# A change to a kernel

A Trainium2 kernel in Tile. Each change is traced through the code before it is run; then its result is given, and at the end why.

## The inputs

From the reference program:

~~~python
D_MODEL = 1024
BATCH = 1
SEQ = 1024
DEPTH = 1
D_MIX = 2 * D_MODEL
SSD_WIDTH = D_MIX // 2
SSD_HEAD_DIM = 64
SSD_HEADS = SSD_WIDTH // SSD_HEAD_DIM
SSD_GROUPS = 2
SSD_HPG = SSD_HEADS // SSD_GROUPS
SSD_STATE = 128
CONV_WIDTH = 4
RET_WIDTH = D_MIX - SSD_WIDTH
RET_HEADS = 8
RET_V_DIM = RET_WIDTH // RET_HEADS
RET_QK_DIM = RET_V_DIM // 2
CHUNK = 128
D_FF = -(-8 * D_MODEL // (3 * 256)) * 256
ROPE_BASE = 10000.0
EPS = 1e-6
DT_MIN = 0.001
DT_MAX = 0.1
BC_WIDTH = SSD_GROUPS * SSD_STATE
CONV_CH = SSD_WIDTH + 2 * BC_WIDTH
QK_WIDTH = RET_HEADS * RET_QK_DIM
PROJ_SIZES = [SSD_WIDTH, CONV_CH, SSD_HEADS, QK_WIDTH, QK_WIDTH, RET_WIDTH, RET_WIDTH]
PROJ_SPLITS = [int(s) for s in np.cumsum(PROJ_SIZES)[:-1]]
D_PROJ = sum(PROJ_SIZES)
kernel_name = "hybrid_ssd_retention_parallel_heads"
_first_inputs = setup_inputs
_narrow_inputs = setup_inputs
~~~

The reference program's inputs, by name, type and shape:

~~~text
x: float32 [1, 1024, 1024]
norm1_w: float32 [1, 1024]
w_in: float32 [1, 1024, 5648]
conv_w: float32 [1, 4, 1536]
conv_b: float32 [1, 1536]
dt_bias: float32 [1, 16]
a_log: float32 [1, 16]
d_skip: float32 [1, 16]
ssd_norm_w: float32 [1, 1024]
ret_norm_w: float32 [1, 1024]
w_out: float32 [1, 2048, 1024]
norm2_w: float32 [1, 1024]
w_gate: float32 [1, 1024, 2816]
w_up: float32 [1, 1024, 2816]
w_down: float32 [1, 2816, 1024]
final_norm_w: float32 [1024]
~~~

## The kernel

This version passes the check below. Parts that the changes do not touch are left out, as marked.

~~~python
from contextlib import ExitStack
import numpy as np
import concourse.bass as bass
import concourse.tile as tile
from concourse import mybir
from concourse._compat import with_exitstack
F32 = mybir.dt.float32
F32R = mybir.dt.float32r
I32 = mybir.dt.int32
AF = mybir.ActivationFunctionType
ALU = mybir.AluOpType
PSUM = bass.MemoryType.PSUM
DRAM = bass.MemoryType.DRAM
P = 128
DM = 1024
SEQ = 1024
TH = 512
NT = TH // P
DFF = 2816
NF = DFF // P
SH, SP_, SG = 16, 64, 2
RH, RD = 8, 64
EPS = 1e-6
C_Z, C_X, C_DT, C_Q, C_K, C_V, C_G = 0, 1024, 2560, 2576, 3088, 3600, 4624
NXB = 12
_o = np.cumsum([0, 128, 128, 128, RH * 128, 8 * 32, 8 * 32, RH, RH, 4])
K_ID, K_TRI, K_SUF, K_RM, K_COS, K_SIN, K_QD, K_KD, K_GC, K_N = [int(v) for v in _o]
# ... lines 28 to 49 left out
_CONST = _constants()
@with_exitstack
def block_kernel(ctx: ExitStack, tc: tile.TileContext, x, norm1_w, w_in, conv_w, conv_b,
# ... lines 53 to 55 left out
    x, w_in, conv_w, w_out = x[0], w_in[0], conv_w[0], w_out[0]
    w_gate, w_up, w_down, out = w_gate[0], w_up[0], w_down[0], out[0]
    sb = ctx.enter_context(tc.tile_pool(name="sb", bufs=1))
    psum = ctx.enter_context(tc.tile_pool(name="psum", bufs=1, space=PSUM))
    dram = ctx.enter_context(tc.tile_pool(name="dram", bufs=1, space=DRAM))
    uid = [0]
    def T(shape, tag, dt=F32, bufs=1):
        uid[0] += 1
        return sb.tile(list(shape), dt, tag=tag, name=f"{tag}_{uid[0]}", bufs=bufs)
    def bank(tag):
        uid[0] += 1
        return psum.tile([P, 512], F32, tag=tag, name=f"{tag}_{uid[0]}", bufs={"L": 5, "M": 3}[tag])
    def dt_(shape, tag, dt=F32):
        return dram.tile(list(shape), dt, tag=tag, name=tag)
    tt, stt, ts = nc.vector.tensor_tensor, nc.vector.scalar_tensor_tensor, nc.vector.tensor_scalar
    act = nc.scalar.activation
    kc = T([P, K_N], "kc")
    rows1 = T([8, P], "rows1")
    rows = T([84, P], "rows")
    nc.scalar.dma_start(kc[:, :K_RM], consts[:, :K_RM])
    nc.scalar.dma_start(rows1, norm1_w[0].rearrange("(k p) -> k p", p=P))
    for r0, n, src in ((0, 8, norm2_w[0].rearrange("(k p) -> k p", p=P)),
                       (8, 48, conv_w.rearrange("j (k p) -> (j k) p", p=P)),
                       (56, 12, conv_b[0].rearrange("(k p) -> k p", p=P)),
                       (68, 8, ret_norm_w[0].rearrange("(k p) -> k p", p=P)),
                       (76, 8, ssd_norm_w[0].rearrange("(k p) -> k p", p=P))):
        nc.gpsimd.dma_start(rows[r0:r0 + n, :], src)
    ident = kc[:, K_ID:K_ID + P]
    tri = kc[:, K_TRI:K_TRI + P]
    hb = T([P, 3 * SH], "hb")
    ones = T([P, P], "ones")
    nc.gpsimd.memset(ones, 1.0)
    def use_small():
        act(hb[:, SH:2 * SH], hb[:, SH:2 * SH], AF.Exp)
        ts(hb[:, SH:2 * SH], hb[:, SH:2 * SH], -1.0, None, op0=ALU.mult)
    def load_small():
        nc.sync.dma_start(kc[:, K_RM:], consts[:, K_RM:])
        for j, src in enumerate((dt_bias, a_log, d_skip)):
            nc.gpsimd.dma_start(hb[:, j * SH:(j + 1) * SH], src[0].partition_broadcast(P))
    dtb = hb[:, 0:SH]
    aneg = hb[:, SH:2 * SH]
    dsk = hb[:, 2 * SH:3 * SH]
    cols = T([P, 92], "cols")
    def make_cols(first):
        b = bank("M")
        src, n, o = (rows1, 8, 0) if first else (rows, 84, 8)
        tc.keep_in_program_order(nc.tensor.transpose(b[:, :n], src, ident[:n, :n]))
        for lo, hi, f in ((0, 8, 1.0),) if first else ((0, 8, 1.0), (8, 76, 0.5), (76, 84, 1.0)):
            act(cols[:, o + lo:o + hi], b[:, lo:hi], AF.Copy, scale=f)
    halo = T([P, NXB, 3], "halo")
    nc.gpsimd.memset(halo, 0.0)
    S = T([P, SG, 512], "S")
    RS = T([P, 4, P], "RS")
    zD = [[dt_([P, DM], f"zD{h}{c}") for c in range(NT)] for h in range(2)]
    vD = [[dt_([P, DM], f"vD{h}{c}") for c in range(NT)] for h in range(2)]
    gD = [[dt_([P, DM], f"gD{h}{c}") for c in range(NT)] for h in range(2)]
    mixD = [[dt_([8, P, TH], f"mixD{h}{s}") for s in range(2)] for h in range(2)]
    rD = [dt_([NT * SH, P], f"rD{h}") for h in range(2)]
    x2D = [[dt_([P, DM], f"x2D{h}{c}") for c in range(NT)] for h in range(2)]
    PRIO = 400
    HT = [f"h{k}" for k in range(8)]
    WS = [f"m{k}" for k in range(6, 14)]
    def mm(o, a, b, start=True, stop=True):
        tc.keep_in_program_order(nc.tensor.matmul(o, a, b, start=start, stop=stop))
    def tr(o, a):
        tc.keep_in_program_order(nc.tensor.transpose(o, a, ident))
    def copy(o, a):
        act(o, a, AF.Copy)
    def rsqrt(dst, src, scale, eps, n):
        w = T([P, 3, 16], "nw", bufs=3)
        v, t, i = w[:, 0, :n], w[:, 1, :n], w[:, 2, :n]
        ts(v, src, scale, eps, op0=ALU.mult, op1=ALU.add)
        ts(i.bitcast(I32), v.bitcast(I32), 1, None, op0=ALU.logical_shift_right)
        ts(dst.bitcast(I32), i.bitcast(I32), -1.0, 1597463007.0, op0=ALU.mult, op1=ALU.add)
        ts(v, v, -0.5, None, op0=ALU.mult)
        for _ in range(3):
            tt(t, dst, v, op=ALU.mult)
            tt(t, t, dst, op=ALU.mult)
            stt(dst, t, 1.5, dst, op0=ALU.add, op1=ALU.mult)
    def split(pair, src):
        act(pair[:, 0], src, AF.Copy)
        tt(pair[:, 1], src, pair[:, 0].bitcast(F32), op=ALU.subtract)
    def sumsq(dst, src):
        act(T([P, 512], "u", bufs=2), src, AF.Square, accum_out=dst)
    steps = []
    newest = {}
    hooks = {}
    def at(i, f):
        hooks.setdefault(i, []).append(f)
    def spread(fs, a, b):
        lo, hi = fs[0][0], fs[-1][0]
        for c, f in fs:
            at(a + int((b - a) * (c - lo) / (hi - lo)), f)
    class Block:
        def __init__(self, cm, lhs, srcs, begin, extra=None, pool="L", hold=None):
            self.cm, self.lhs, self.srcs, self.begin, self.extra = cm, lhs, srcs, begin, extra
            self.n = sum(n for _, _, n in srcs)
            self.K = srcs[0][0].shape[0] // P
            self.pool, self.hold = pool, hold
            self.first = len(steps)
            self.raw, self.pair = {}, {}
            steps.extend((self, k) for k in range(self.K))
            self.last = len(steps) - 1
        def load(self, k):
            raw = T([P, 512], "wr", bufs=5)
            o = 0
            for w, c0, n in self.srcs:
                nc.sync.dma_start(raw[:, o:o + n], w[k * P:(k + 1) * P, c0:c0 + n])
                o += n
            self.raw[k] = raw
        def divide(self, k):
            raw, n = self.raw.pop(k), self.n
            if self.hold and k >= self.K - 8:
                pair = T([P, 2, 512], self.hold[k - self.K + 8], F32R)
            else:
                pair = T([P, 2, 512], "wp", F32R, bufs=3)
            newest["act"] = act(pair[:, 0, :n], raw[:, :n], AF.Copy).ins
            newest["dve"] = tt(pair[:, 1, :n], raw[:, :n], pair[:, 0, :n].bitcast(F32),
                               op=ALU.subtract).ins
            self.pair[k] = pair
            if self.extra is not None:
                self.extra(k)
        def three(self, ps, j, k, wp):
            n, a = self.n, self.lhs()[k]
            s = slice(j * P, (j + 1) * P)
            st, sp = k == 0, k == self.K - 1
            if self.cm:
                mm(ps, wp[:, 0, s], a[:, 0, :], st, False)
                mm(ps, wp[:, 0, s], a[:, 1, :], False, False)
                mm(ps, wp[:, 1, s], a[:, 0, :], False, sp)
            else:
                mm(ps[:, :n], a[:, 0, s], wp[:, 0, :n], st, False)
                mm(ps[:, :n], a[:, 0, s], wp[:, 1, :n], False, False)
                mm(ps[:, :n], a[:, 1, s], wp[:, 0, :n], False, sp)
        def run(self, k):
            if k == 0:
                self.evac = self.begin(self)
                self.ps = [bank(self.pool) if self.pool else next(any_bank) for _ in range(4)]
            k0 = self.K - 8
            if self.hold and k >= k0:
                j, q = divmod(k - k0, 2)
                for kk in range(k0 + 4 * q, k0 + 4 * q + 4):
                    self.three(self.ps[j], j, kk, self.pair[kk])
                if q:
                    with tc.high_priority(PRIO):
# ... lines 201 to 208 left out
    def banks():
        while True:
            for t in "LLLLLMMM":
                yield bank(t)
    any_bank = banks()
    def ahead(i):
        n = i + 3
        for b, k in steps[i:i + 9]:
            if b.hold:
                g = b.last - 7
                if g - 3 <= i <= b.last:
                    n = max(n, min(b.last + 1, g + 2 * (i - g + 3)))
        return min(n, len(steps))
# ... lines 222 to 238 left out
    def norm_pieces(get, wcol, tags, res):
        st = {}
        def scale():
            xt, ssq = get()
            rs = T([P, NT], "rs", bufs=2)
# ... lines 244 to 248 left out
        def one(k):
            def f():
                b = bank("M")
                for t in range(NT):
                    tr(b[:, t * P:(t + 1) * P], st["x"][t][:, k * P:(k + 1) * P])
                hp = T([P, 2, TH], tags[k], F32R)
                w = cols[:, wcol + k:wcol + k + 1]
                act(hp[:, 0, :], b, AF.Copy, scale=w)
                stt(hp[:, 1, :], b, w, hp[:, 0, :].bitcast(F32), op0=ALU.mult, op1=ALU.subtract)
                res.append(hp)
            return f
        return scale, [one(k) for k in range(8)]
    def load_x(h):
        xt = []
        ssq = T([P, NT, 2], "ssq2", bufs=2)
        for t in range(NT):
            a = T([P, DM], f"x{t}")
            nc.sync.dma_start(a, x[h * TH + t * P:h * TH + (t + 1) * P, :])
            for b in range(2):
                sumsq(ssq[:, t, b:b + 1], a[:, b * 512:(b + 1) * 512])
            xt.append(a)
        return xt, ssq
    H = [{"hT": []}, {"hT": []}]
    def xbc_block(h, b):
        d = H[h]
        def conv(c, u, dst):
            def f():
                w = [cols[:, 16 + q * NXB + c:16 + q * NXB + c + 1] for q in range(4)]
                act(dst, u[:, 3:], AF.Identity, scale=w[3], bias=cols[:, 64 + c:65 + c])
                for q in range(3):
                    stt(dst, u[:, q:q + TH], w[q], dst, op0=ALU.mult, op1=ALU.add)
                t = T([P, TH], "u", bufs=2)
                act(t, dst, AF.Tanh)
                stt(dst, t, 1.0, dst, op0=ALU.add, op1=ALU.mult)
            return f
        def begin(blk):
            d.setdefault("xbc", [])
            d["xbc"] += [T([P, 2, TH], f"m{2 * b}"), T([P, 2, TH], f"m{2 * b + 1}")]
            us = {}
            def evac(j, ps):
                c = 4 * b + j
                if j % 2 == 0:
                    us[j // 2] = T([P, 2, TH + 3], f"m{14 + j // 2}")
                u = us[j // 2][:, j % 2, :]
                nc.gpsimd.tensor_copy(u[:, :3], halo[:, c, :])
                copy(u[:, 3:], ps[j])
                if h == 0:
                    nc.gpsimd.tensor_copy(halo[:, c, :], u[:, TH:])
                at(blk.last + 1 + 2 * j, conv(c, u, d["xbc"][c // 2][:, c % 2, :]))
            return evac
        return Block(True, lambda: d["hT"], [(w_in, C_X + 512 * b, 512)], begin)
    def spill_block(h, c0, b, dst, hold=None):
        def begin(blk):
            st = {}
            def evac(t, ps):
                if t % 2 == 0:
                    st[t // 2] = T([P, 2, 512], f"x{6 + t // 2}")
                s = st[t // 2][:, t % 2, :]
                copy(s, ps[t])
                nc.sync.dma_start(dst[t][:, b * 512:(b + 1) * 512], s)
            return evac
        return Block(False, lambda: H[h]["hT"], [(w_in, c0 + 512 * b, 512)], begin, hold=hold)
    def qk_block(h, b):
        d = H[h]
        c0, n = ((C_DT, 272), (C_Q + 256, 384), (C_K + 128, 384))[b]
        q0, nq, k0, nk = ((0, 4, 0, 0), (4, 4, 0, 2), (0, 0, 2, 6))[b]
        nh = nq + nk
        np_, p0 = nh // 2, (0, 2, 5)[b]
        def v(a):
            return a.rearrange("p (h j d) -> p h j d", j=2, d=32)
        def begin(blk):
            if b == 0:
                d["qk"] = T([P, 8, TH], "qk")
                d["ktok"] = T([P, NT, RH * RD], "ktok")
                d["dtr"] = T([P, NT, SH], "dtr", bufs=2)
            ev, rr = {}, {}
            def rope(t):
                def f():
                    g = h * NT + t
                    ab = T([P, 2, 512], f"m{14 + t % 2}")
                    A, B = ab[:, 0, :nh * RD], ab[:, 1, :nh * RD]
                    r = rr[t] = ev[t // 2][:, t % 2, :]
                    def bc(k):
                        return kc[:, k + 32 * g:k + 32 * g + 32].unsqueeze(1).unsqueeze(1) \
                            .to_broadcast([P, nh, 2, 32])
                    en = v(r[:, :nh * RD])
                    tt(v(A), en, bc(K_COS), op=ALU.mult)
                    tt(v(B), en, bc(K_SIN), op=ALU.mult)
                    ro = v(r[:, :nh * RD])
                    tt(ro[:, :, 0, :], v(A)[:, :, 0, :], v(B)[:, :, 1, :], op=ALU.subtract)
                    tt(ro[:, :, 1, :], v(B)[:, :, 0, :], v(A)[:, :, 1, :], op=ALU.add)
                    if nk:
                        nc.gpsimd.tensor_tensor(
                            d["ktok"][:, t, k0 * RD:(k0 + nk) * RD].rearrange(
                                "p (h d) -> p h d", d=RD),
                            r[:, nq * RD:nh * RD].rearrange("p (h d) -> p h d", d=RD),
                            kc[:, K_KD + k0:K_KD + k0 + nk].unsqueeze(2).to_broadcast([P, nk, RD]),
                            op=ALU.mult)
                return f
            def turn(t):
                def f():
                    m = bank("M")
                    for j in range(np_):
                        tr(m[:, j * P:(j + 1) * P], rr[t][:, j * P:(j + 1) * P])
                    act(d["qk"][:, p0:p0 + np_, t * P:(t + 1) * P],
                        m[:, :np_ * P].rearrange("p (j q) -> p j q", q=P), AF.Copy)
                return f
            def evac(t, pss):
                ps = pss[t]
                o = 16 if b == 0 else 0
                if b == 0:
                    tt(d["dtr"][:, t, :], ps[:, :SH], dtb, op=ALU.add)
                if t % 2 == 0:
                    ev[t // 2] = T([P, 2, 512], f"x{6 + t // 2}")
                e = ev[t // 2][:, t % 2, :]
                if nq:
                    tt(e[:, :nq * RD].rearrange("p (h d) -> p h d", d=RD),
                       ps[:, o:o + nq * RD].rearrange("p (h d) -> p h d", d=RD),
                       kc[:, K_QD + q0:K_QD + q0 + nq].unsqueeze(2).to_broadcast([P, nq, RD]),
                       op=ALU.mult)
                if nk:
                    act(e[:, nq * RD:nh * RD], ps[:, o + nq * RD:o + nh * RD], AF.Copy)
                at(blk.last + (1, 2, 4, 5)[t], rope(t))
                at(blk.last + (4, 5, 7, 7)[t], turn(t))
            return evac
        return Block(False, lambda: d["hT"], [(w_in, c0, n)], begin)
    def dt_stage(h):
        d = H[h]
        n = NT * SH
        w = T([P, 7, n], "dtw")
        xr = d["dtr"].rearrange("p c h -> p (c h)")
        u, s, s2, q, dA = (w[:, j, :] for j in range(5))
        dt, dte = w[:, 5, :], w[:, 6, :]
        act(u, xr, AF.Abs)
        act(u, u, AF.Exp, scale=-1.0)
        ts(s, u, 2.0, None, op0=ALU.add)
        nc.vector.reciprocal(s, s)
        tt(s, s, u, op=ALU.mult)
        tt(s2, s, s, op=ALU.mult)
        ts(q, s2, 1.0 / 17, None, op0=ALU.mult)
        for m in (15, 13, 11, 9, 7, 5, 3):
            stt(q, q, 1.0 / m, s2, op0=ALU.add, op1=ALU.mult)
        stt(q, q, 1.0, s, op0=ALU.add, op1=ALU.mult)
        ts(u, xr, 0.0, None, op0=ALU.max)
        stt(dt, q, 2.0, u, op0=ALU.mult, op1=ALU.add)
        tt(dA.rearrange("p (c h) -> p c h", h=SH), dt.rearrange("p (c h) -> p c h", h=SH),
           aneg.unsqueeze(1).to_broadcast([P, NT, SH]), op=ALU.mult)
        d["dt"], d["dte"], d["dA"] = dt, dte, dA
    def cs_stage(h):
        d = H[h]
        n = NT * SH
        dA = d["dA"]
        b = bank("M")
        mm(b[:, 0:n], tri, dA)
        mm(b[:, n:2 * n], kc[:, K_SUF:K_SUF + P], dA)
        mm(b[:, 2 * n:3 * n], ones, dA)
        mm(b[:n, 3 * n:3 * n + P], dA, tri)
        a = T([n, P], "at")
        nc.vector.tensor_copy(a, b[:n, 3 * n:3 * n + P])
        nc.sync.dma_start(rD[h], a)
        ex = T([P, 4, n], "ex", bufs=2)
        nc.vector.tensor_copy(ex[:, 0, :], b[:, :n])
        act(ex[:, 1:4, :], b[:, :3 * n].rearrange("p (j n) -> p j n", n=n), AF.Exp)
        tt(d["dte"], d["dt"], ex[:, 2, :], op=ALU.mult)
        d["ex"] = ex
    def hbc(a, c, g, n=SP_):
        o = c * SH + g * 8
        return a[:, o:o + 8].unsqueeze(2).to_broadcast([P, 8, n])
    def v8(a, n=SP_):
        return a.rearrange("p (h d) -> p h d", d=n)
    def ring(tags):
        i = [0]
        def W(shape):
            i[0] += 1
            return T(shape, tags[(i[0] - 1) % len(tags)])
        return W
    def ssd_pieces(h, W):
        d = H[h]
        st = {}
        def s0(c, g):
            def f():
                r0 = c * SH + g * 8
                E = st["E", c, g] = W([P, 8, P])
                nc.sync.dma_start(E, rD[h][r0:r0 + 8, :].partition_broadcast(P))
                if g == 0:
                    z = T([P, DM], f"x{4 + c % 2}")
                    nc.sync.dma_start(z, zD[h][c])
                    tz = W([P, DM])
                    act(tz, z, AF.Tanh, scale=0.5)
                    stt(z, tz, 1.0, z, op0=ALU.add, op1=ALU.mult)
                    st[c] = z, T([P, 2], "ss", bufs=2)
            return f
        def s1(c, g):
            def f():
                ex, xbc = d["ex"], d["xbc"]
                cs = slice(c * P, (c + 1) * P)
                r0 = c * SH + g * 8
                E = st.pop(("E", c, g))
                bT, cT = xbc[4][:, g, cs], xbc[5][:, g, cs]
                bc = bank("M")
                tr(bc[:, :P], bT)
                mm(bc[:, P:2 * P], bT, cT)
                b2 = W([P, 1024])
                btok, cbm, xdte = b2[:, 0:P], b2[:, P:2 * P], b2[:, 512:1024]
                act(btok, bc[:, :P], AF.Copy)
                tt(cbm, bc[:, P:2 * P], tri, op=ALU.mult)
                xp = bank("M")
                for j in range(4):
                    ch = 4 * g + j
                    tr(xp[:, j * P:(j + 1) * P], xbc[ch // 2][:, ch % 2, cs])
                xw = W([P, 2, 512])
                xd, xdt = xw[:, 0, :], xw[:, 1, :]
                tt(v8(xdt), v8(xp), hbc(d["dt"], c, g), op=ALU.mult)
                for q in range(8):
                    hs = slice(q * SP_, (q + 1) * SP_)
                    act(xdte[:, hs], xp[:, hs], AF.Copy, scale=d["dte"][:, r0 + q:r0 + q + 1])
                    act(xd[:, hs], xp[:, hs], AF.Copy, scale=dsk[:, 8 * g + q:8 * g + q + 1])
                for q in range(8):
                    ts(E[:, q, :], E[:, q, :], ex[:, 0, r0 + q:r0 + q + 1], 0.0,
                       op0=ALU.subtract, op1=ALU.min)
                act(E, E, AF.Exp)
                tt(E, E, cbm.unsqueeze(1).to_broadcast([P, 8, P]), op=ALU.mult)
                st[c, g] = E, btok, xdte, xd, xdt, cT
            return f
        def s2(c, g):
            def f():
                ex = d["ex"]
                z, ss = st[c]
                E, btok, xdte, xd, xdt, cT = st.pop((c, g))
                first = h == 0 and c == 0
                yp = bank("M")
                for q in range(8):
                    mm(yp[:, q * SP_:(q + 1) * SP_], E[:, q, :], xdt[:, q * SP_:(q + 1) * SP_])
                y = T([P, 512], "u", bufs=2)
                if first:
                    tt(y, yp, xd, op=ALU.add)
                else:
                    yo = bank("M")
                    mm(yo, cT, S[:, g, :])
                    tt(v8(y), v8(yo), hbc(ex[:, 1, :], c, g), op=ALU.mult)
                    tt(y, yp, y, op=ALU.add)
                    tt(y, y, xd, op=ALU.add)
                zg = z[:, g * 512:(g + 1) * 512]
                tt(zg, y, zg, op=ALU.mult)
                act(y, zg, AF.Square, accum_out=ss[:, g:g + 1])
                if not (h == 1 and c == NT - 1):
                    sp = bank("M")
                    mm(sp, btok, xdte)
                    if first:
                        nc.vector.tensor_copy(S[:, g, :], sp)
                    else:
                        tt(v8(S[:, g, :]), v8(S[:, g, :]), hbc(ex[:, 3, :], c, g), op=ALU.mult)
                        tt(S[:, g, :], S[:, g, :], sp, op=ALU.add)
                if g == 1:
                    rs = T([P, 2], "rs2", bufs=2)
                    rsqrt(rs, ss, 1.0 / 512, 4 * EPS, 2)
                    for q in range(SG):
                        zq = z[:, q * 512:(q + 1) * 512]
                        ts(zq, zq, rs[:, q:q + 1], None, op0=ALU.mult)
            return f
        def s3(c):
            def f():
                z, _ = st.pop(c)
                o = W([P, 8, P])
                for g in range(SG):
                    m = bank("M")
                    for j in range(4):
                        i = 4 * g + j
                        tr(m[:, j * P:(j + 1) * P], z[:, i * P:(i + 1) * P])
                    act(o[:, 4 * g:4 * g + 4, :], m.rearrange("p (j q) -> p j q", q=P), AF.Copy)
                nc.sync.dma_start(mixD[h][0][:, :, c * P:(c + 1) * P].rearrange("j p q -> p j q"),
                                  o)
            return f
        o = []
        for c in range(NT):
            o += [(c - 0.2, s0(c, 0)), (c, s1(c, 0)), (c + 0.05, s0(c, 1)), (c + 0.27, s1(c, 1)),
                  (c + 0.5, s2(c, 0)), (c + 0.78, s2(c, 1)), (c + 1.4, s3(c))]
        return sorted(o, key=lambda q: q[0])
    def ret_pieces(h, W):
        d = H[h]
        st = {}
        def r1(c):
            def f():
                qk = d["qk"]
                cs = slice(c * P, (c + 1) * P)
                v = T([P, DM], f"x{2 * (c % 2)}")
                nc.sync.dma_start(v, vD[h][c])
                gr = T([P, DM], f"x{2 * (c % 2) + 1}")
                nc.sync.dma_start(gr, gD[h][c])
                gate = W([P, DM])
                act(gate, gr, AF.Tanh, scale=0.5)
                stt(gate, gate, 1.0, gr, op0=ALU.add, op1=ALU.mult)
                sc = W([P, RH, P])
                for b in range(2):
                    m = bank("M")
                    r = slice(64 * b, 64 * b + 64)
                    for j in range(4):
                        mm(m[:, j * P:(j + 1) * P], qk[r, 4 + j, cs], qk[r, j, cs])
                    tt(sc[:, 4 * b:4 * b + 4, :].rearrange("p j q -> p (j q)"), m,
                       kc[:, K_RM + 512 * b:K_RM + 512 * (b + 1)], op=ALU.mult)
                st[c] = v, gate, sc
            return f
        def r2(c):
            def f():
                qk, ktok = d["qk"], d["ktok"]
                cs = slice(c * P, (c + 1) * P)
                first = h == 0 and c == 0
                v, gate, sc = st.pop(c)
                yn = W([P, RH, P])
                bs = T([P, RH, 6], "bs", bufs=2)
                for b in range(2):
                    m = bank("M")
                    r = slice(64 * b, 64 * b + 64)
                    for j in range(4):
                        q = 2 * j + b
                        o = m[:, j * P:(j + 1) * P]
                        mm(o, sc[:, 4 * b + j, :], v[:, q * P:(q + 1) * P], True, first)
                        if not first:
                            mm(o, qk[r, j, cs], RS[r, j, :], False, True)
                    yb = yn.rearrange("p (j b) q -> p j b q", b=2)[:, :, b, :]
                    act(yb, m.rearrange("p (j q) -> p j q", q=P), AF.Copy)
                if not (h == 1 and c == NT - 1):
                    sp = bank("M")
                    for q in range(RH):
                        r = slice(64 * (q % 2), 64 * (q % 2) + 64)
                        mm(sp[r, (q // 2) * P:(q // 2 + 1) * P],
                           ktok[:, c, q * RD:(q + 1) * RD], v[:, q * P:(q + 1) * P])
                    if first:
                        nc.vector.tensor_copy(RS.rearrange("p j q -> p (j q)"), sp)
                    else:
                        for p in range(4):
                            stt(RS[:, p, :], RS[:, p, :], kc[:, K_GC + p:K_GC + p + 1],
                                sp[:, p * P:(p + 1) * P], op0=ALU.mult, op1=ALU.add)
                for q in range(RH):
                    nc.vector.bn_stats(out=bs[:, q, :], in_=yn[:, q, :])
                mv = T([P, 4, RH], "mv", bufs=2)
                mu, va, dd, rs = (mv[:, j, :] for j in range(4))
                tt(mu, bs[:, :, 1], bs[:, :, 4], op=ALU.add)
                ts(mu, mu, 0.5, None, op0=ALU.mult)
                tt(dd, bs[:, :, 1], bs[:, :, 4], op=ALU.subtract)
                tt(dd, dd, dd, op=ALU.mult)
                tt(va, bs[:, :, 2], bs[:, :, 5], op=ALU.add)
                ts(va, va, 1.0 / P, None, op0=ALU.mult)
                stt(va, dd, 0.25, va, op0=ALU.mult, op1=ALU.add)
                rsqrt(rs, va, 1.0, EPS, RH)
                for q in range(RH):
                    ts(yn[:, q, :], yn[:, q, :], mu[:, q:q + 1], rs[:, q:q + 1],
                       op0=ALU.subtract, op1=ALU.mult)
                yf = yn.rearrange("p j q -> p (j q)")
                tt(yf, yf, gate, op=ALU.mult)
                st[c] = yn
            return f
        def r3(c):
            def f():
                yn = st.pop(c)
                o = W([P, 8, P])
                for b in range(2):
                    m = bank("M")
                    for j in range(4):
                        tr(m[:, j * P:(j + 1) * P], yn[:, 4 * b + j, :])
                    act(o[:, 4 * b:4 * b + 4, :], m.rearrange("p (j q) -> p j q", q=P), AF.Copy)
                nc.sync.dma_start(mixD[h][1][:, :, c * P:(c + 1) * P].rearrange("j p q -> p j q"),
                                  o)
            return f
        o = []
        for c in range(NT):
            o += [(c, r1(c)), (c + 0.35, r2(c)), (c + 1.15, r3(c))]
        return sorted(o, key=lambda q: q[0])
    def out_blocks(h):
        d = H[h]
        def extra(k):
            raw = T([P, 512], "wr", bufs=5)
            nc.sync.dma_start(raw, mixD[h][k // 8][k % 8])
            pair = T([P, 2, TH], f"m{k}", F32R)
            w = cols[:, 84 + k:85 + k] if k < 8 else cols[:, 68 + k:69 + k]
            act(pair[:, 0], raw, AF.Copy, scale=w)
            stt(pair[:, 1], raw, w, pair[:, 0].bitcast(F32), op0=ALU.mult, op1=ALU.subtract)
            d.setdefault("mix", []).append(pair)
        def begin(b):
            def f(blk):
                cs = slice(b * 512, (b + 1) * 512)
                if b == 0:
                    d["x2"] = [T([P, DM], f"x{4 * (1 - h) + t}") for t in range(NT)]
                    d["ssq"] = T([P, NT, 2], "ssq2", bufs=2)
                    for t in range(NT):
                        nc.sync.dma_start(d["x2"][t], x[h * TH + t * P:h * TH + (t + 1) * P, :])
                def evac(t, ps):
                    xr = d["x2"][t]
                    tt(xr[:, cs], ps[t], xr[:, cs], op=ALU.add)
                    nc.sync.dma_start(x2D[h][t][:, cs], xr[:, cs])
                    sumsq(d["ssq"][:, t, b:b + 1], xr[:, cs])
                return evac
            return f
        for b in range(2):
            yield Block(False, lambda: d["mix"], [(w_out, b * 512, 512)], begin(b),
                        extra if b == 0 else None)
    def gate_up_block(h, b):
        d = H[h]
        def begin(blk):
            if b == 0:
                d["aT"] = [T([P, 2, TH], f"m{k}", F32R) for k in range(16)]
                q1 = T([P, 4, 2, TH], "qk", F32R)
                q2 = T([P, 2, 2, TH], "ktok", F32R)
                d["aT"] += [q1[:, k] for k in range(4)] + [q2[:, k] for k in range(2)]
            def evac(j, ps):
                if j < 2:
                    return
                f = 2 * b + j - 2
                g, u = ps[j - 2], ps[j]
                if j == 2:
                    t = T([P, 2, TH], "S")
                    t, a = t[:, 0, :], t[:, 1, :]
                else:
                    t, a = T([P, TH], "u", bufs=2), T([P, TH], "u", bufs=2)
                act(t, g, AF.Tanh, scale=0.5)
                stt(t, t, 1.0, g, op0=ALU.add, op1=ALU.mult)
                stt(a, u, 0.5, t, op0=ALU.mult, op1=ALU.mult)
                split(d["aT"][f], a)
            return evac
        return Block(True, lambda: d["hT2"], [(w_gate, 256 * b, 256), (w_up, 256 * b, 256)], begin,
                     pool=None)
    def down_block(h, b):
        d = H[h]
        def begin(blk):
            cs = slice(b * 512, (b + 1) * 512)
            if b == 0:
                d["x3"] = [T([P, DM], f"x{4 * (1 - h) + t}") for t in range(NT)]
                d["ssq3"] = T([P, NT, 2], "fq", bufs=2)
                for t in range(NT):
                    nc.sync.dma_start(d["x3"][t], x2D[h][t])
            def evac(t, ps):
                xr, ssq = d["x3"][t], d["ssq3"]
                tt(xr[:, cs], ps[t], xr[:, cs], op=ALU.add)
                sumsq(ssq[:, t, b:b + 1], xr[:, cs])
                if b == 1:
                    s = T([P, 2], "fs", bufs=4)
                    tt(s[:, 0:1], ssq[:, t, 0:1], ssq[:, t, 1:2], op=ALU.add)
                    rsqrt(s[:, 1:2], s[:, 0:1], 1.0 / DM, EPS, 1)
                    stt(xr, xr, s[:, 1:2], wbf[0], op0=ALU.mult, op1=ALU.mult)
                    nc.sync.dma_start(out[h * TH + t * P:h * TH + (t + 1) * P, :], xr)
            return evac
        return Block(False, lambda: d["aT"], [(w_down, b * 512, 512)], begin,
                     hold=HT if h == 1 and b == 1 else None)
    wbf = []
    def in_blocks(h):
        m = {"z0": lambda: spill_block(h, C_Z, 0, zD[h], [f"m{k}" for k in range(8)]
                                       if h == 0 else None),
             "z1": lambda: spill_block(h, C_Z, 1, zD[h])}
        for b in range(3):
            m[f"c{b}"] = lambda b=b: xbc_block(h, b)
            m[f"q{b}"] = lambda b=b: qk_block(h, b)
        for b in range(2):
            m[f"v{b}"] = lambda b=b: spill_block(h, C_V, b, vD[h])
            m[f"g{b}"] = lambda b=b: spill_block(h, C_G, b, gD[h])
        order = ("z0 q0 c0 q1 c1 q2 c2 z1 v0 v1 g0 g1", "z0 c0 z1 c1 c2 q0 q1 v0 q2 v1 g0 g1")[h]
        return {n: m[n]() for n in order.split()}
    for h in range(2):
        H[h]["I"] = in_blocks(h)
    for h in range(2):
        H[h]["O"] = list(out_blocks(h))
    for h in range(2):
        d = H[h]
        d["GU"] = [gate_up_block(h, b) for b in range(NF // 2)]
        d["D"] = [down_block(h, b) for b in range(2)]
    A0 = H[0]["I"]["z0"]
    xin = [T([P, DM], f"x{t}") for t in range(NT)]
    H[0]["hT"] += [T([P, 2, TH], HT[k], F32R) for k in range(8)]
    def first_load(t):
        nc.sync.dma_start(xin[t], x[t * P:(t + 1) * P, :])
    def first_norm(t):
        q = T([P, 4], "fs", bufs=4)
        for b in range(2):
            sumsq(q[:, b:b + 1], xin[t][:, b * 512:(b + 1) * 512])
        tt(q[:, 2:3], q[:, 0:1], q[:, 1:2], op=ALU.add)
        rsqrt(q[:, 3:4], q[:, 2:3], 1.0 / DM, EPS, 1)
        ts(xin[t], xin[t], q[:, 3:4], None, op0=ALU.mult)
    def first_turn(t):
        for g in range(2):
            b = bank("M")
            for j in range(4):
                k = 4 * g + j
                tr(b[:, j * P:(j + 1) * P], xin[t][:, k * P:(k + 1) * P])
            for j in range(4):
                k = 4 * g + j
                hp = H[0]["hT"][k][:, :, t * P:(t + 1) * P]
                w, o = cols[:, k:k + 1], b[:, j * P:(j + 1) * P]
                act(hp[:, 0, :], o, AF.Copy, scale=w)
                stt(hp[:, 1, :], o, w, hp[:, 0, :].bitcast(F32), op0=ALU.mult, op1=ALU.subtract)
    first_load(0)
    for k in range(2):
        A0.load(k)
    first_load(1)
    for k in range(2, 4):
        A0.load(k)
    for t in (2, 3):
        first_load(t)
    issued[0] = 4
    first_norm(0)
    make_cols(True)
    first_turn(0)
    load_small()
    def late_small():
        with tc.issue_after(newest["act"]), tc.issue_after(newest["dve"]):
            use_small()
            make_cols(False)
    at(12, late_small)
    for t in range(1, NT):
        at(2 * t - 2, lambda t=t: first_norm(t))
        at(2 * t - 1, lambda t=t: first_turn(t))
    I0, I1 = H[0]["I"], H[1]["I"]
    s0 = I0["z1"].first
    at(s0 + 1, lambda: dt_stage(0))
    at(s0 + 6, lambda: cs_stage(0))
    spread(ssd_pieces(0, ring(WS)), s0 + 8, I0["g1"].last - 2)
    s1 = I1["q1"].first
    at(s1 + 1, lambda: dt_stage(1))
    at(s1 + 6, lambda: cs_stage(1))
    spread(ssd_pieces(1, ring(WS)), s1 + 8, I1["g1"].last - 2)
    got = {}
    def ld():
        got["x"] = load_x(1)
    at(I0["g0"].first, ld)
    scale, ks = norm_pieces(lambda: got["x"], 0, HT, H[1]["hT"])
    at(I0["g1"].first - 1, scale)
    for k in range(8):
        at(I0["g1"].first + k + (k < 7), ks[k])
    spread(ret_pieces(0, ring(WS)), I1["z0"].first + 2, I1["q0"].last - 1)
    spread(ret_pieces(1, ring(HT)), H[0]["O"][0].first + 2, H[0]["O"][1].last - 2)
    for h in range(2):
        d = H[h]
        d["hT2"] = []
        scale, ks = norm_pieces(lambda d=d: (d["x2"], d["ssq"]), 8, HT, d["hT2"])
        s0 = (H[1]["O"][0] if h == 0 else H[0]["D"][0]).first
        at(s0 + 2, scale)
        for k in range(8):
            at(s0 + 5 + 2 * k, ks[k])
    def load_final():
        wbf.append(T([P, DM], "wb0"))
        nc.gpsimd.dma_start(wbf[0], final_norm_w.partition_broadcast(P))
    at(H[0]["GU"][2].first, load_final)
    run_all(0, len(steps))
_INS = ['x', 'norm1_w', 'w_in', 'conv_w', 'conv_b', 'dt_bias', 'a_log', 'd_skip', 'ssd_norm_w',
        'ret_norm_w', 'w_out', 'norm2_w', 'w_gate', 'w_up', 'w_down', 'final_norm_w']
_OUTS = [((1, 1024, 1024), 'float32')]
def kernel(**inputs):
    import concourse.bacc as _bacc
    from concourse.bass_utils import run_bass_kernel_spmd as _run
    nc = _bacc.Bacc("TRN2", target_bir_lowering=False, num_devices=1)
    arrays, args = {}, []
    for name in _INS + ["consts"]:
        a = np.ascontiguousarray(_CONST if name == "consts" else inputs[name])
        arrays[f"in_{name}_dram"] = a
        args.append(nc.dram_tensor(f"in_{name}_dram", a.shape, mybir.dt.from_np(a.dtype),
                                   kind="ExternalInput").ap())
    for i, (shape, dtype) in enumerate(_OUTS):
        dt = mybir.dt.from_np(np.dtype(dtype))
        args.append(nc.dram_tensor(f"out_{i}_dram", shape, dt, kind="ExternalOutput").ap())
# ... lines 806 to 811 left out
~~~

## The check

Each version is built for the chip and then run in the instruction-level simulator with its race detector on. The run must end, and the outputs must be finite and agree with the reference within bounds. A version can fail by a data race, a semaphore race, a deadlock, NaN or inf, wrong values, a read of memory that it has not written, or a refusal by the build. The simulator fills memory that was never written with NaN and refuses most reads of bytes that still belong to an earlier tile. Tile gives a tile its slot at its first write; tiles of one tag take their slots in the order in which the code first writes them, while other ready work may be reordered; a deadlock over slots is found when the kernel is built. The race detector takes semaphore waits and drains, with what follows from them, as order. Queue order serves between TensorE's matmuls and transposes, except in the row-tile case below; on another engine it does not order a compute instruction's write after an earlier compute instruction's read, whatever the distance. It also counts as data races, when nothing orders them, two engines on one PSUM bank and 32-partition quadrant, reads included; two matmuls from different row tiles of one tiling mode into one bank and quadrant; and two Pool instructions in which different Q7 cores both read or both write the same 16 partitions, the cores being counted from each operand's start partition. A wait on an engine's compute instruction covers its earlier compute instructions. Most reads of SBUF or PSUM bytes last written under another tensor's name are refused, padding included.

## Change 1, to the kernel above

~~~diff
--- before.py
+++ after.py
@@ -82,7 +82,8 @@
         nc.gpsimd.dma_start(rows[r0:r0 + n, :], src)
     ident = kc[:, K_ID:K_ID + P]
     tri = kc[:, K_TRI:K_TRI + P]
-    hb = T([P, 3 * SH], "hb")
+    hb = T([P, 2 * SH], "hb")
+    dcol = T([P, 8], "dcol")
     ones = T([P, P], "ones")
     nc.gpsimd.memset(ones, 1.0)
     def use_small():
@@ -90,11 +91,14 @@
         ts(hb[:, SH:2 * SH], hb[:, SH:2 * SH], -1.0, None, op0=ALU.mult)
     def load_small():
         nc.sync.dma_start(kc[:, K_RM:], consts[:, K_RM:])
-        for j, src in enumerate((dt_bias, a_log, d_skip)):
+        for j in range(2):
+            nc.gpsimd.dma_start(dcol[64 * j:64 * j + 64, :],
+                                d_skip[0].rearrange("(k j) -> j k", j=2)[j]
+                                .partition_broadcast(64))
+        for j, src in enumerate((dt_bias, a_log)):
             nc.gpsimd.dma_start(hb[:, j * SH:(j + 1) * SH], src[0].partition_broadcast(P))
     dtb = hb[:, 0:SH]
     aneg = hb[:, SH:2 * SH]
-    dsk = hb[:, 2 * SH:3 * SH]
     cols = T([P, 92], "cols")
     def make_cols(first):
         b = bank("M")
@@ -106,7 +110,7 @@
     nc.gpsimd.memset(halo, 0.0)
     S = T([P, SG, 512], "S")
     RS = T([P, 4, P], "RS")
-    zD = [[dt_([P, DM], f"zD{h}{c}") for c in range(NT)] for h in range(2)]
+    zD = [dt_([8, P, TH], f"zD{h}") for h in range(2)]
     vD = [[dt_([P, DM], f"vD{h}{c}") for c in range(NT)] for h in range(2)]
     gD = [[dt_([P, DM], f"gD{h}{c}") for c in range(NT)] for h in range(2)]
     mixD = [[dt_([8, P, TH], f"mixD{h}{s}") for s in range(2)] for h in range(2)]
@@ -147,10 +151,12 @@
         for c, f in fs:
             at(a + int((b - a) * (c - lo) / (hi - lo)), f)
     class Block:
-        def __init__(self, cm, lhs, srcs, begin, extra=None, pool="L", hold=None):
+        def __init__(self, cm, lhs, srcs, begin, extra=None, pool="L", hold=None,
+                     r0=0, K=None):
             self.cm, self.lhs, self.srcs, self.begin, self.extra = cm, lhs, srcs, begin, extra
             self.n = sum(n for _, _, n in srcs)
-            self.K = srcs[0][0].shape[0] // P
+            self.K = K or srcs[0][0].shape[0] // P
+            self.r0 = r0
             self.pool, self.hold = pool, hold
             self.first = len(steps)
             self.raw, self.pair = {}, {}
@@ -160,7 +166,7 @@
             raw = T([P, 512], "wr", bufs=5)
             o = 0
             for w, c0, n in self.srcs:
-                nc.sync.dma_start(raw[:, o:o + n], w[k * P:(k + 1) * P, c0:c0 + n])
+                nc.sync.dma_start(raw[:, o:o + n], w[(self.r0 + k) * P:(self.r0 + k + 1) * P, c0:c0 + n])
                 o += n
             self.raw[k] = raw
         def divide(self, k):
@@ -176,7 +182,7 @@
             if self.extra is not None:
                 self.extra(k)
         def three(self, ps, j, k, wp):
-            n, a = self.n, self.lhs()[k]
+            n, a = self.n, self.lhs()[self.r0 + k]
             s = slice(j * P, (j + 1) * P)
             st, sp = k == 0, k == self.K - 1
             if self.cm:
@@ -297,6 +303,18 @@
                 at(blk.last + 1 + 2 * j, conv(c, u, d["xbc"][c // 2][:, c % 2, :]))
             return evac
         return Block(True, lambda: d["hT"], [(w_in, C_X + 512 * b, 512)], begin)
+    def z_block(h, b):
+        def begin(blk):
+            st = {}
+            def evac(j, ps):
+                if j % 2 == 0:
+                    st[j // 2] = T([P, 2, 512], f"x{6 + j // 2}")
+                s = st[j // 2][:, j % 2, :]
+                act(s, ps[j], AF.Tanh, scale=0.5)
+                stt(s, s, 1.0, ps[j], op0=ALU.add, op1=ALU.mult)
+                nc.sync.dma_start(zD[h][4 * b + j], s)
+            return evac
+        return Block(True, lambda: H[h]["hT"], [(w_in, C_Z + 512 * b, 512)], begin)
     def spill_block(h, c0, b, dst, hold=None):
         def begin(blk):
             st = {}
@@ -431,25 +449,23 @@
                 E = st["E", c, g] = W([P, 8, P])
                 nc.sync.dma_start(E, rD[h][r0:r0 + 8, :].partition_broadcast(P))
                 if g == 0:
-                    z = T([P, DM], f"x{4 + c % 2}")
-                    nc.sync.dma_start(z, zD[h][c])
-                    tz = W([P, DM])
-                    act(tz, z, AF.Tanh, scale=0.5)
-                    stt(z, tz, 1.0, z, op0=ALU.add, op1=ALU.mult)
-                    st[c] = z, T([P, 2], "ss", bufs=2)
+                    z = T([P, 8, P], f"x{4 + c % 2}")
+                    nc.sync.dma_start(z, zD[h][:, :, c * P:(c + 1) * P].rearrange("j p q -> p j q"))
+                    st[c] = z
             return f
         def s1(c, g):
             def f():
                 ex, xbc = d["ex"], d["xbc"]
                 cs = slice(c * P, (c + 1) * P)
                 r0 = c * SH + g * 8
+                first = h == 0 and c == 0
                 E = st.pop(("E", c, g))
                 bT, cT = xbc[4][:, g, cs], xbc[5][:, g, cs]
                 bc = bank("M")
                 tr(bc[:, :P], bT)
                 mm(bc[:, P:2 * P], bT, cT)
-                b2 = W([P, 1024])
-                btok, cbm, xdte = b2[:, 0:P], b2[:, P:2 * P], b2[:, 512:1024]
+                b2 = T([P, 2, P], "bc", bufs=2)
+                btok, cbm = b2[:, 0, :], b2[:, 1, :]
                 act(btok, bc[:, :P], AF.Copy)
                 tt(cbm, bc[:, P:2 * P], tri, op=ALU.mult)
                 xp = bank("M")
@@ -457,67 +473,72 @@
                     ch = 4 * g + j
                     tr(xp[:, j * P:(j + 1) * P], xbc[ch // 2][:, ch % 2, cs])
                 xw = W([P, 2, 512])
-                xd, xdt = xw[:, 0, :], xw[:, 1, :]
+                xdte, xdt = xw[:, 0, :], xw[:, 1, :]
                 tt(v8(xdt), v8(xp), hbc(d["dt"], c, g), op=ALU.mult)
                 for q in range(8):
                     hs = slice(q * SP_, (q + 1) * SP_)
                     act(xdte[:, hs], xp[:, hs], AF.Copy, scale=d["dte"][:, r0 + q:r0 + q + 1])
-                    act(xd[:, hs], xp[:, hs], AF.Copy, scale=dsk[:, 8 * g + q:8 * g + q + 1])
+                C = None
+                if not first:
+                    C = W([P, 8, P])
+                    act(C, E, AF.Exp)
+                    tt(C, C, cT.unsqueeze(1).to_broadcast([P, 8, P]), op=ALU.mult)
                 for q in range(8):
                     ts(E[:, q, :], E[:, q, :], ex[:, 0, r0 + q:r0 + q + 1], 0.0,
                        op0=ALU.subtract, op1=ALU.min)
                 act(E, E, AF.Exp)
                 tt(E, E, cbm.unsqueeze(1).to_broadcast([P, 8, P]), op=ALU.mult)
-                st[c, g] = E, btok, xdte, xd, xdt, cT
+                st[c, g] = E, C, btok, xdte, xdt
             return f
         def s2(c, g):
             def f():
-                ex = d["ex"]
-                z, ss = st[c]
-                E, btok, xdte, xd, xdt, cT = st.pop((c, g))
-                first = h == 0 and c == 0
+                ex, xbc = d["ex"], d["xbc"]
+                cs = slice(c * P, (c + 1) * P)
+                z = st[c]
+                E, C, btok, xdte, xdt = st.pop((c, g))
                 yp = bank("M")
-                for q in range(8):
-                    mm(yp[:, q * SP_:(q + 1) * SP_], E[:, q, :], xdt[:, q * SP_:(q + 1) * SP_])
+                for j in range(4):
+                    for src, dec in ((xdt, E), (S[:, g, :], C)):
+                        if dec is None:
+                            continue
+                        for b in range(2):
+                            q = 2 * j + b
+                            mm(yp[64 * b:64 * b + 64, j * P:(j + 1) * P],
+                               src[:, q * SP_:(q + 1) * SP_], dec[:, q, :],
+                               dec is E, dec is C or C is None)
                 y = T([P, 512], "u", bufs=2)
-                if first:
-                    tt(y, yp, xd, op=ALU.add)
-                else:
-                    yo = bank("M")
-                    mm(yo, cT, S[:, g, :])
-                    tt(v8(y), v8(yo), hbc(ex[:, 1, :], c, g), op=ALU.mult)
-                    tt(y, yp, y, op=ALU.add)
-                    tt(y, y, xd, op=ALU.add)
-                zg = z[:, g * 512:(g + 1) * 512]
+                for j in range(4):
+                    ch = 4 * g + j
+                    js = slice(j * P, (j + 1) * P)
+                    stt(y[:, js], xbc[ch // 2][:, ch % 2, cs], dcol[:, ch:ch + 1], yp[:, js],
+                        op0=ALU.mult, op1=ALU.add)
+                zg = z[:, 4 * g:4 * g + 4, :].rearrange("p j q -> p (j q)")
                 tt(zg, y, zg, op=ALU.mult)
-                act(y, zg, AF.Square, accum_out=ss[:, g:g + 1])
+                act(y, zg, AF.Square)
+                tt(y[:, :256], y[:, :256], y[:, 256:], op=ALU.add)
+                q2 = T([P, P], "q2", bufs=3)
+                tt(q2, y[:, :P], y[:, P:2 * P], op=ALU.add)
+                st["q2", c, g] = q2
                 if not (h == 1 and c == NT - 1):
                     sp = bank("M")
                     mm(sp, btok, xdte)
-                    if first:
+                    if C is None:
                         nc.vector.tensor_copy(S[:, g, :], sp)
                     else:
                         tt(v8(S[:, g, :]), v8(S[:, g, :]), hbc(ex[:, 3, :], c, g), op=ALU.mult)
                         tt(S[:, g, :], S[:, g, :], sp, op=ALU.add)
                 if g == 1:
-                    rs = T([P, 2], "rs2", bufs=2)
-                    rsqrt(rs, ss, 1.0 / 512, 4 * EPS, 2)
-                    for q in range(SG):
-                        zq = z[:, q * 512:(q + 1) * 512]
-                        ts(zq, zq, rs[:, q:q + 1], None, op0=ALU.mult)
+                    nc.sync.dma_start(
+                        mixD[h][0][:, :, cs].rearrange("j p q -> p j q"), st.pop(c))
             return f
         def s3(c):
             def f():
-                z, _ = st.pop(c)
-                o = W([P, 8, P])
+                if c == 0:
+                    d["ss"] = T([P, SG, NT], "ss", bufs=2)
+                b = bank("M")
                 for g in range(SG):
-                    m = bank("M")
-                    for j in range(4):
-                        i = 4 * g + j
-                        tr(m[:, j * P:(j + 1) * P], z[:, i * P:(i + 1) * P])
-                    act(o[:, 4 * g:4 * g + 4, :], m.rearrange("p (j q) -> p j q", q=P), AF.Copy)
-                nc.sync.dma_start(mixD[h][0][:, :, c * P:(c + 1) * P].rearrange("j p q -> p j q"),
-                                  o)
+                    mm(b[:, g:g + 1], st.pop(("q2", c, g)), ones[:, :1])
+                act(d["ss"][:, :, c], b[:, :SG], AF.Copy)
             return f
         o = []
         for c in range(NT):
@@ -624,24 +645,32 @@
             act(pair[:, 0], raw, AF.Copy, scale=w)
             stt(pair[:, 1], raw, w, pair[:, 0].bitcast(F32), op0=ALU.mult, op1=ALU.subtract)
             d.setdefault("mix", []).append(pair)
-        def begin(b):
+        def begin(b, i):
             def f(blk):
                 cs = slice(b * 512, (b + 1) * 512)
-                if b == 0:
+                if b == 0 and i == 0:
                     d["x2"] = [T([P, DM], f"x{4 * (1 - h) + t}") for t in range(NT)]
                     d["ssq"] = T([P, NT, 2], "ssq2", bufs=2)
                     for t in range(NT):
                         nc.sync.dma_start(d["x2"][t], x[h * TH + t * P:h * TH + (t + 1) * P, :])
+                    d["rs"] = T([P, SG, NT], "rs2", bufs=2)
+                    rsqrt(d["rs"].rearrange("p g c -> p (g c)"),
+                          d["ss"].rearrange("p g c -> p (g c)"), 1.0 / 512, 4 * EPS, SG * NT)
                 def evac(t, ps):
                     xr = d["x2"][t]
+                    if i < 2:
+                        stt(xr[:, cs], ps[t], d["rs"][:, i, t:t + 1], xr[:, cs],
+                            op0=ALU.mult, op1=ALU.add)
+                        return
                     tt(xr[:, cs], ps[t], xr[:, cs], op=ALU.add)
                     nc.sync.dma_start(x2D[h][t][:, cs], xr[:, cs])
                     sumsq(d["ssq"][:, t, b:b + 1], xr[:, cs])
                 return evac
             return f
         for b in range(2):
-            yield Block(False, lambda: d["mix"], [(w_out, b * 512, 512)], begin(b),
-                        extra if b == 0 else None)
+            for i, (r0, K) in enumerate(((0, 4), (4, 4), (8, 8))):
+                yield Block(False, lambda: d["mix"], [(w_out, b * 512, 512)], begin(b, i),
+                            (lambda k, r0=r0: extra(r0 + k)) if b == 0 else None, r0=r0, K=K)
     def gate_up_block(h, b):
         d = H[h]
         def begin(blk):
@@ -691,16 +720,16 @@
                      hold=HT if h == 1 and b == 1 else None)
     wbf = []
     def in_blocks(h):
-        m = {"z0": lambda: spill_block(h, C_Z, 0, zD[h], [f"m{k}" for k in range(8)]
-                                       if h == 0 else None),
-             "z1": lambda: spill_block(h, C_Z, 1, zD[h])}
+        m = {}
         for b in range(3):
             m[f"c{b}"] = lambda b=b: xbc_block(h, b)
             m[f"q{b}"] = lambda b=b: qk_block(h, b)
         for b in range(2):
-            m[f"v{b}"] = lambda b=b: spill_block(h, C_V, b, vD[h])
+            m[f"z{b}"] = lambda b=b: z_block(h, b)
+            m[f"v{b}"] = lambda b=b: spill_block(
+                h, C_V, b, vD[h], [f"m{k}" for k in range(8)] if h == b == 0 else None)
             m[f"g{b}"] = lambda b=b: spill_block(h, C_G, b, gD[h])
-        order = ("z0 q0 c0 q1 c1 q2 c2 z1 v0 v1 g0 g1", "z0 c0 z1 c1 c2 q0 q1 v0 q2 v1 g0 g1")[h]
+        order = ("v0 q0 c0 q1 c1 q2 c2 z0 z1 v1 g0 g1", "z0 c0 z1 c1 c2 q0 q1 v0 q2 v1 g0 g1")[h]
         return {n: m[n]() for n in order.split()}
     for h in range(2):
         H[h]["I"] = in_blocks(h)
@@ -710,7 +739,7 @@
         d = H[h]
         d["GU"] = [gate_up_block(h, b) for b in range(NF // 2)]
         d["D"] = [down_block(h, b) for b in range(2)]
-    A0 = H[0]["I"]["z0"]
+    A0 = H[0]["I"]["v0"]
     xin = [T([P, DM], f"x{t}") for t in range(NT)]
     H[0]["hT"] += [T([P, 2, TH], HT[k], F32R) for k in range(8)]
     def first_load(t):
@@ -756,7 +785,7 @@
         at(2 * t - 2, lambda t=t: first_norm(t))
         at(2 * t - 1, lambda t=t: first_turn(t))
     I0, I1 = H[0]["I"], H[1]["I"]
-    s0 = I0["z1"].first
+    s0 = I0["z0"].first
     at(s0 + 1, lambda: dt_stage(0))
     at(s0 + 6, lambda: cs_stage(0))
     spread(ssd_pieces(0, ring(WS)), s0 + 8, I0["g1"].last - 2)
@@ -773,7 +802,7 @@
     for k in range(8):
         at(I0["g1"].first + k + (k < 7), ks[k])
     spread(ret_pieces(0, ring(WS)), I1["z0"].first + 2, I1["q0"].last - 1)
-    spread(ret_pieces(1, ring(HT)), H[0]["O"][0].first + 2, H[0]["O"][1].last - 2)
+    spread(ret_pieces(1, ring(HT)), H[0]["O"][0].first + 2, H[0]["O"][-1].last - 2)
     for h in range(2):
         d = H[h]
         d["hT2"] = []
~~~

### Trace

1. Hunks in order.
 - `hb` shrinks to 2*SH, and `dcol` [128, 8] is new.
 - `load_small` fills `dcol` by two DMAs of 64 partitions; `dsk` goes.
 - `zD` becomes one DRAM tile [8, 128, 512] per half.
 - `Block` gains `r0` and `K`, used in load and `three`.
 - `z_block` is new: channel-major, staging in x6/x7, gating applied before the store.
 - `s0` loads z as [P, 8, P]; `s1` makes C; `b2` moves to tag "bc".
 - `s2` writes `yp` in two 64-partition halves, adds the skip from `dcol`, makes `q2` and stores z to mixD. `s3` sums `q2` by matmul.
 - `out_blocks` yields six blocks per half instead of two.
 - The half-0 order becomes "v0 q0 c0 q1 c1 q2 c2 z0 z1 v1 g0 g1". `A0` is v0 and `s0` is `I0["z0"].first`. The `ret_pieces` end uses `O[-1]`.

2. `dcol[64*j+p, k]` receives d_skip[2k+j]. Channel block k holds heads 2k (partitions 0-63) and 2k+1 (64-127), so the mapping is right. Both halves, all 128 partitions, are written in `load_small`, ahead of any SSD piece. `hb` keeps two 16-column fields, and no printed line reads the third any more.

3. Are the split matmuls in `s2` sound? For j=0 the order is E b=0, E b=1, C b=0, C b=1. E starts with True, clearing bits in quadrants 0-1 for b=0 and 2-3 for b=1. C then adds on columns 0-127, where the bits are set. At j=1 the start clears bits again, but the j=0 group has finished and its data stay. The Trainium skill's PSUM page says `first_mm` clears bits and not data, per bank and written quadrant. Contraction uses all 128 rows, so b selects column tiles, not different row tiles. At j=3 the same holds. When C is None, start and stop are both True. The output partition 64b+p in block j is channel 128j+64b+p, matching `xbc[ch // 2][:, ch % 2, cs]`.

4. Is C right? `act(C, E, AF.Exp)` precedes the in-place subtraction on E in the code, so it sees the broadcast cumulative sums; Tile orders the later write to E. C times cT, against S as stationary operand, gives the carried state term. At h=0, c=0, C is None, and S is first written by `tensor_copy`. Each `stt` into `y` has one PSUM input (`yp`), which is legal.

5. Ring slots: a chunk takes E, xw, C, E, xw, C, six of the eight WS tags. `s2(c,0)` and `s2(c,1)` at c+0.5 and c+0.78 consume them before `s0(c+1,0)` at c+0.8. No circular wait shows. `q2` has 3 buffers: chunk 0 uses two, `s3(0)` at 1.4 reads both, and `s2(1,0)` follows at 1.5. z alternates x4/x5, and chunk 0's z is stored at 0.78, well before 1.8. These close.

6. Output blocks: for (r0, K) = (0,4), (4,4), (8,8), weight rows (r0+k)*128 and `lhs()[r0+k]` agree, and `extra(r0+k)` appends mix entries 0..15 in order. i=0 and i=1 scale by `d["rs"][:, i, t]`, token on partition; i=2 adds the retention half and stores x2D. `d["ss"]` has all four columns from `s3(0..3)`, the last no later than the spread's end, `g1.last - 2`, before O. `rsqrt` gets n=8, within its 16 columns. The 4*EPS matches the doubled gate.

7. Now the moved read of zD. `s0` does `nc.sync.dma_start(z, zD[h][:, :, c * P:(c + 1) * P]...)`, all eight channel blocks. Blocks 0-3 come from z0, blocks 4-7 from z1 through `zD[h][4 * b + j]`. When does each occur for h=0? Let B = `I0["z0"].first`. With K=8, z0 covers B..B+7, z1 B+8..B+15, v1 B+16..B+23, g0 to B+31, g1 to B+39.

8. The spread runs from `s0 + 8` = B+8 to `I0["g1"].last - 2` = B+37, a span of 29 over keys -0.2 to 4.4. The first piece, `s0(0, 0)`, sits at B+8, z1's own k=0 step. z1's `evac` needs a finished accumulation, whose stop flag is at k=7, step B+15. `s0(1, 0)` has key 0.8, so int(29*1.0/4.6) = 6, step B+14, also before B+15. `s0(2, 0)` is int(12.6) = 12, step B+20, after it. The old code had z1 itself at B..B+7, so its +8 fell after all z stores.

9. Could the hook dispatch make this late enough? The `run_all` lines are left out. But hook numbers are step numbers: `conv` goes to `blk.last + 1 + 2 * j`, and the half-1 norm pieces reach `g1.first + 7` for use at the next block. Also `self.evac = self.begin(self)` is only set at z1's k == 0. z1's stores cannot be traced at or before B+8.

10. What does the load then see? Tile takes dependencies from code order, so the load of chunk 0 waits for z0's stores to blocks 0-3, while z1's stores become later writes that wait behind this read. No slot deadlock arises. Blocks 4-7, tokens 0-255, have no earlier writer under any name: the DRAM tag is used once. The DMA reads bytes never written, on every schedule.

11. Half 1: order "z0 c0 z1 ..." puts both z blocks ahead of q1, where `s1` begins, so that half is clean. The v0 hold (m0..m7) replaces z0's in the same position, and c0 takes m0/m1 afterwards as before. vD[0] is complete before `ret_pieces(0)`.

12. Weighing: no build refusal or race was found ahead of the zD read. That read is certain, because the loads for chunks 0 and 1 are written before z1 stores channels 512-1023. NaN would follow through `tt(zg, y, zg)` into mixD and the output if the read itself were let through. The forecast is a failure by reading DRAM that was never written, with NaN as the alternative label for the same fault.

Verdict before the run: it reads memory that it has not written, or goes out of bounds (chance of passing: 4 in 100).

### Result

The version produced NaN or inf.

~~~text
NonfiniteError: zD0_82 has 65536 nan elements, 50%
~~~

## Trying a fix

Steps 8 and 10 found this fault. The message's `zD0_82` is half 0's z tile: one chunk load covers 8*128*128 = 131072 elements, and unwritten blocks 4-7 are 65536 of them, the 50%. The changed `s0` must again follow z1.

~~~diff
--- before.py
+++ after.py
@@ -786,5 +786,5 @@
         at(2 * t - 1, lambda t=t: first_turn(t))
     I0, I1 = H[0]["I"], H[1]["I"]
-    s0 = I0["z0"].first
+    s0 = I0["z1"].first
     at(s0 + 1, lambda: dt_stage(0))
     at(s0 + 6, lambda: cs_stage(0))
~~~

With B = z0's first step, z1 ends at B+15 and the first chunk load moves to B+16, after both z blocks' stores. `dt_stage`, `cs_stage` and the pieces keep their order. The span to B+37 shrinks from 29 to 21 steps, so slots and banks turn over among fewer block steps, but no circular wait appears. A hidden numerical fault in the new SSD or output arithmetic is the main remaining risk. Chance of passing: 87 in 100.

The patched version passed the check.

The run confirms that with `s0 = I0["z1"].first` the loads of z meet written bytes and that the shorter span brings no deadlock or wrong value; the patched version was not run on a chip. The patch cures the fault. It gives up the overlap of z1's steps with the first SSD pieces; `dt_stage` and `cs_stage` move from z0's steps (B+1 and B+6) to z1's (B+9 and B+14). "must again follow z1" is too strong: delaying the z loads in `ssd_pieces` together with the `s2` pieces that use them could also do.

## Why change 1 failed

The rule comes from the code and the check: a load traced before a store cannot wait for it, and the simulator fills unwritten memory with NaN. The original kernel had the same `s0 + 8`, but `s0` was the first step of z1, the later of the two z blocks, so all eight steps of z1 lay before the first load. By the code a chip would be harmed too: stale DRAM contents would gate half the channels of tokens 0 to 255.

The trace in hindsight. Steps 7 and 8 decided it: `s0(0, 0)` at B+8 against z1's stores at B+15. Their numbers recount correctly, B+14 for `s0(1, 0)` and B+20 for `s0(2, 0)` included. The check reported NaN in zD0, the outcome that step 12 kept as the alternative for the same fault.

Step 5 is false for the first chunk of half 0: "a chunk takes E, xw, C, E, xw, C, six of the eight WS tags". With `first`, C is None, so that chunk takes four; the conclusion survives, and the patched version passed with the same ring.

Step 9 leaned on the left-out `run_all`; the failing run settles that the hook does not run late enough. The second bad load, chunk 1, lies beyond where the message stops.

To carry over. When a change reorders producer blocks or moves the start step of their consumers, recompute the step of each load against the last step of every block that writes any part of the range it reads.
